# A change to a kernel

A Trainium2 kernel in Tile. Each change is traced through the code before it is run; then its result is given, and at the end why.

## The inputs

From the reference program:

~~~python
D_MODEL = 1024
BATCH = 1
SEQ = 1024
DEPTH = 1
D_MIX = D_MODEL
HEAD_DIM = 64
D_ATTN = D_MIX // 2
N_Q_HEADS = D_ATTN // HEAD_DIM
N_KV_HEADS = 2
Q_PER_KV = N_Q_HEADS // N_KV_HEADS
WINDOW = 128
BLOCK = WINDOW
D_SSM = D_MIX - D_ATTN
SSM_GROUP = 16
N_SSM_GROUPS = D_SSM // SSM_GROUP
STATE = 64
D_KV = N_KV_HEADS * HEAD_DIM
D_IN = D_ATTN + 2 * D_KV + D_SSM
D_FF = ((8 * D_MODEL // 3 + 127) // 128) * 128
N_MOD = 9
EPS = 1e-6
kernel_name = "hybrid_swa_sinks_s5_macaron_sandwich_adaln"
~~~

The reference program's inputs, by name, type and shape:

~~~text
x: float32 [1, 1024, 1024]
c: float32 [1, 1024]
w_ada: float32 [1, 1024, 9216]
b_ada: float32 [1, 9216]
g_pre_ff1: float32 [1, 1024]
g_post_ff1: float32 [1, 1024]
w1_gate: float32 [1, 1024, 2816]
w1_up: float32 [1, 1024, 2816]
w1_down: float32 [1, 2816, 1024]
g_pre_mix: float32 [1, 1024]
g_post_mix: float32 [1, 1024]
w_in: float32 [1, 1024, 1280]
attn_sinks: float32 [1, 8]
ssm_a_re: float32 [1, 32, 64]
ssm_a_im: float32 [1, 32, 64]
ssm_log_step: float32 [1, 32]
ssm_b_re: float32 [1, 32, 64, 16]
ssm_b_im: float32 [1, 32, 64, 16]
ssm_c_re: float32 [1, 32, 16, 64]
ssm_c_im: float32 [1, 32, 16, 64]
ssm_d: float32 [1, 512]
ssm_w_glu: float32 [1, 512, 512]
ssm_b_glu: float32 [1, 512]
g_attn_out: float32 [1, 512]
g_ssm_out: float32 [1, 512]
w_out: float32 [1, 1024, 1024]
g_pre_ff2: float32 [1, 1024]
g_post_ff2: float32 [1, 1024]
w2_gate: float32 [1, 1024, 2816]
w2_up: float32 [1, 1024, 2816]
w2_down: float32 [1, 2816, 1024]
~~~

## The kernel

This version passes the check below. Parts that the changes do not touch are left out, as marked.

~~~python
from contextlib import ExitStack
import numpy as np
import concourse.bass as bass
import concourse.tile as tile
from concourse import mybir
from concourse.masks import make_identity
from concourse._compat import with_exitstack
F32 = mybir.dt.float32
F32R = mybir.dt.float32r
I32 = mybir.dt.int32
AF = mybir.ActivationFunctionType
ALU = mybir.AluOpType
MUL, ADD, SUB, MAX, MIN = ALU.mult, ALU.add, ALU.subtract, ALU.max, ALU.min
P = 128
D = 1024
NK = 8
NT = 8
# ... lines 18 to 22 left out
NEG = -1.0e30
@with_exitstack
def tile_layer(ctx: ExitStack, tc: tile.TileContext, a: dict, out: bass.AP, stage: str = "all"):
    nc = tc.nc
    pe, act, dve, pool, sp = nc.tensor, nc.scalar, nc.vector, nc.gpsimd, nc.sync
    cp = ctx.enter_context(tc.tile_pool(name="consts", bufs=1))
    sb = ctx.enter_context(tc.tile_pool(name="slots", bufs=1))
    sm = ctx.enter_context(tc.tile_pool(name="small", bufs=4))
    ps = ctx.enter_context(tc.tile_pool(name="banks", bufs=1, space=bass.MemoryType.PSUM))
    dr = ctx.enter_context(tc.tile_pool(name="dram", bufs=1, space=bass.MemoryType.DRAM))
    uid = [0]
    def slot(tag, shape, dt=F32):
        uid[0] += 1
        return sb.tile([P] + list(shape), dt, tag=tag, name=f"{tag}_{uid[0]}")
    def bank(tag, shape=(512,)):
        uid[0] += 1
        return ps.tile([P] + list(shape), F32, tag=tag, name=f"{tag}_{uid[0]}")
    def small(n, name):
        uid[0] += 1
        return sm.tile([P, n], F32, tag=f"s_{name}_{n}", name=f"s{uid[0]}")
    class Rot:
        def __init__(self, *tags):
            self.tags, self.i = tags, 0
        def __call__(self):
            t = self.tags[self.i % len(self.tags)]
            self.i += 1
            return t
    def names(c, *idx):
        return tuple(f"{c}{i}" for i in idx)
    def split(hi, lo, src, eng=dve):
        act.copy(hi, src)
        eng.tensor_tensor(lo, src, hi.bitcast(F32), op=SUB)
# ... lines 55 to 59 left out
    def pinned(f, *args, hold=True):
        traced = nc.cur_bb.bb.instructions
        n = len(traced)
        r = f(*args)
        for i in list(traced[n:]):
            prev = last_of.get(i.engine)
            if prev is not None:
                tc.add_manual_dep(
                    i, prev.name, mybir.DependencyInfo(mybir.DependencyClass.NoSync, mybir.DependencyReason.DATA),
                    reason="pinned",
                )
            if hold:
                last_of[i.engine] = i
        return r
# ... lines 74 to 77 left out
    ones = cp.tile([P, 2], F32, name="ones")
# ... lines 79 to 83 left out
    r8 = cp.tile([P, 16], F32, name="r8")
    rstd_a, rstd_s, ss_a = (cp.tile([P, 8], F32, name=x) for x in ("rstd_a", "rstd_s", "ss_a"))
# ... lines 86 to 102 left out
    e_d = dr.tile([4, P, 4, 2, P], F32, name="e_d")
    f_d = dr.tile([4, P, 2, 4, P], F32, name="f_d")
    tw_d = dr.tile([4, P, 2, 512], F32, name="tw_d")
# ... lines 106 to 115 left out
    def rstd_of(ss, n, count):
        v = small(n, "rsv")
        dve.tensor_scalar(v, ss, 1.0 / count, EPS, op0=MUL, op1=ADD)
        return rsqrt(v, n)
    def row_rstd(src, junk):
        ss = small(1, "ss")
        act.activation(junk, src, AF.Square, accum_out=ss)
# ... lines 123 to 140 left out
    def gate_store(n):
        pt = bank(tr_rot(), [P])
# ... lines 143 to 145 left out
    def scale_cols(n, v, ks=slice(0, 8)):
# ... lines 147 to 151 left out
    def turned(xs, b, scale=None):
        pt = bank(tr_rot(), [4, P])
# ... lines 154 to 161 left out
    def to_hf(t, xs, hf, *ns, scale=None):
        for b, n in enumerate(ns):
            pt = turned(xs, b, scale)
            for kk in range(4):
                k = 4 * b + kk
                dst = hf[k][:, t * P : (t + 1) * P]
# ... lines 168 to 181 left out
    def to_mix(t, xs, stage, b, i):
        pt = turned(xs, b)
        for kk in range(4):
            k = 4 * b + kk
            dst, src = by_j(stage[k], 16 * i, 16), pt[:, kk, :].rearrange("p (j l) -> p j l", j=8)
# ... lines 187 to 191 left out
    def to_mix_four(k, f, hm, rot):
        pt = bank(f"b{4 + k % 4}", [4, P])
        for t in range(4):
            pe.transpose(pt[:, t, :], f[t][:, k * P : (k + 1) * P], ident)
        stage = slot(rot(), [512])
        dst = stage.rearrange("p (j t l) -> p t j l", j=8, t=4)
# ... lines 198 to 207 left out
    def epilogue(n, t, f, grow, x_tag, j_tag, g_tag, normed, eng=dve):
# ... lines 209 to 211 left out
        eng.tensor_tensor(g, f, grow, op=MUL)
# ... lines 213 to 217 left out
    def epilogue_four(n, f, grow, junks, x_tags, junk_tag, normed):
        halves = slice(0, 512), slice(512, D)
        ss = small(8, "ss4")
        X = {}
        def part(h, t):
# ... lines 223 to 248 left out
    def epilogue_half(n, t, f, grow, x_tag, j_tag, normed):
# ... lines 250 to 253 left out
        lo, hi = halves
# ... lines 255 to 273 left out
    class Weights:
# ... lines 275 to 283 left out
        def load(self, u, c):
            if u >= NF or (u, c) in self.raw:
                return
            r = slot(self.r_rot(), [2, 512])
            sp.dma_start(r, self.w[u // 2, u % 2, c])
            self.raw[u, c] = r
            self.state.setdefault(u, {})
# ... lines 291 to 303 left out
        def sum(self, n):
# ... lines 305 to 310 left out
            r0, r1, st = self.raw[u, 0], self.raw[u, 1], self.state[u]
# ... lines 312 to 322 left out
        def conv(self, upto):
            while self.n < min(upto, len(self.seq)):
                u, m = self.seq[self.n]
                self.sum(self.n)
                op = slot(self.w_rot(), [2, 512], F32R)
                split(op[:, 0], op[:, 1], self.src.pop(self.n))
                self.ops[u, m] = op
                self.n += 1
                if m == "4":
                    for i in range(2):
                        self.load(u + 2, i)
                self.sum(self.n)
    A_OF = {"1": "a11", "2": "a12", "3": "s4", "4": "a22", "5": "s1", "6": "s2", "7": "s3"}
    class GateUp:
# ... lines 337 to 389 left out
        def sums(self, pair, dst):
            a11, a12, a21, a22 = (self.st[i] for i in ((0, 0), (0, 1), (1, 0), (1, 1)))
            s1, s2, s3, s4 = dst
# ... lines 393 to 395 left out
        def rest(self, hook, pin):
# ... lines 397 to 399 left out
            def step(u, m):
                op, x = wt.ops.pop((u, m)), self.A[A_OF[m]]
                st = U.setdefault(u, {})
                opens = m in "152"
                if opens:
                    st["b", CHAIN[m]] = bank(self.pb_rot())
                pb = st["b", CHAIN[m]]
                for k in range(4):
                    wk = op[:, :, k * P : (k + 1) * P]
                    mm3(pb, wk[:, 0], wk[:, 1], x[k][:, 0], x[k][:, 1], opens and k == 0, k == 3, m in "6743")
                def done(r, f, src, dst):
                    if u % 2 == 0:
                        act.activation(dst, src, AF.Silu)
                        st[r, f] = dst
                    else:
                        s = U[u - 1][r, f]
                        dve.tensor_tensor(s, s, src, op=MUL)
                        self.result(u // 2, r, f, s)
                def new(key):
                    st[key] = slot(o_rot(), [512])
                    return st[key]
                def add(dst):
                    dve.tensor_tensor(dst, dst, pb, op=ADD)
                    return dst
                if m == "1":
                    act.copy(new("c11"), pb)
                elif m == "5":
                    act.copy(new("c22"), pb)
                elif m == "6":
                    act.copy(new("c12"), pb)
                elif m == "2":
                    done(0, 0, add(st["c11"]), st["c11"])
                elif m == "7":
                    done(1, 1, add(st["c22"]), st["c22"])
                elif m == "3":
                    done(0, 1, add(st["c12"]), st["c12"])
                elif m == "4":
                    done(1, 0, pb, new("c21") if u % 2 == 0 else None)
                    if u % 2:
                        self.sums(u // 2, [st["c11"], st["c22"], st["c12"], slot(o_rot(), [512])])
            for i, (u, m) in enumerate(wt.seq):
                pin(wt.conv, i + 3)
                pin(step, u, m)
# ... lines 443 to 447 left out
    def down(n, wd, then, hook, last):
# ... lines 449 to 451 left out
        raw_rots = [Rot(*names("a", 20, 21, 22, 23)), Rot(*names("a", 11, 12, 13, 14, 15, 27)), Rot(*names("h", *range(6)))]
        a_rot, w_rot, piece_rot = Rot(*names("r", 0, 1, 2, 3)), Rot(*names("w", 0, 1, 2, 3)), Rot("t0", "t1")
        last_rot = Rot("a27", "w0", "w1", "r1")
        t1s, pb = {}, {}
        pieces = [(t, c, min(4, NH_F - c)) for t in range(4) for c in range(0, NH_F, 4)]
        state = {"load": 0, "sum": 0, "conv": 0, "lload": 0, "lconv": 0}
        def upto(key, n_, most, f):
            while state[key] < min(n_, most):
                f(state[key])
                state[key] += 1
        def load(s):
            m, i = PRODUCTS[s // NH_F], s % NH_F
            g = slot(raw_rots[0 if s < 4 else 1 if m != "7" else 2](), [512])
            sp.dma_start(g, g_d[i, int(m) - 1])
            raw[s] = g
            if m in "12":
                c = int(m) - 1
                if c == 0:
                    L[i] = slot(f"a{i}", [2, 512])
                tc.keep_in_program_order(sp.dma_start(L[i][:, c], wd[i, c, :, 0]))
            if LAG <= s < 2 * NH_F + LAG:
                c, i = divmod(s - LAG, NH_F)
                if c == 0:
                    R[i] = slot(f"a{16 + i}", [2, 512])
                tc.keep_in_program_order(sp.dma_start(R[i][:, c], wd[i, c, :, 1]))
        def sums(s):
            m, i = PRODUCTS[s // NH_F], s % NH_F
            k = s - NH_F - LAG
            if 0 <= k < NH_F:
                dve.tensor_tensor(R[k][:, 0], R[k][:, 1], R[k][:, 0], op=SUB)
            if m == "6":
                dve.tensor_tensor(L[i][:, 0], L[i][:, 0], R[i][:, 0], op=ADD)
            elif m == "5":
                t1s[i] = slot(piece_rot(), [512])
                dve.tensor_tensor(t1s[i], R[i][:, 1], L[i][:, 0], op=SUB)
            elif m == "3":
                dve.tensor_tensor(L[i][:, 1], L[i][:, 1], L[i][:, 0], op=SUB)
        def conv(s):
            m, i = PRODUCTS[s // NH_F], s % NH_F
            upto("load", s + 1, ns, load)
            upto("sum", s + 1, ns, sums)
            src = t1s.pop(i) if m == "5" else {"1": L, "2": L, "6": L, "3": R, "7": R}[m][i][:, m in "23"]
            g = raw.pop(s)
            x, w = slot(a_rot(), [2, 512], F32R), slot(w_rot(), [2, 512], F32R)
            split(x[:, 0], x[:, 1], g)
            split(w[:, 0], w[:, 1], src)
            ops[s] = (x, w)
            upto("load", s + 7 if s > 3 else s + 5, ns, load)
        def last_load(s):
            t, c, nc_ = pieces[s]
            g = slot(piece_rot(), [nc_, P])
            sp.dma_start(g, g_d[c : c + nc_, 3, :, t * P : (t + 1) * P].rearrange("i p t -> p i t"))
            last_raw[s] = g
        def last_conv(s):
            upto("lload", s + 1, len(pieces), last_load)
            g = last_raw.pop(s)
            x = slot(last_rot(), [2, pieces[s][2], P], F32R)
            split(x[:, 0], x[:, 1], g)
            last_ops[s] = x
            upto("lload", s + 3, len(pieces), last_load)
        f = [None] * NT
        lo, hi = slice(0, 512), slice(512, D)
        on_first, on_both = epilogue_four(
            n, f, lambda: grow, Rot("h6", "h7"), names("a", 11, 12, 13, 14), "a15", then is not None)
        for s in range(ns):
            m, i = PRODUCTS[s // NH_F], s % NH_F
            upto("conv", s + 3, ns, conv)
            x, w = ops.pop(s)
            goes_on = m in "673"
            if i == 0 and not goes_on:
                pb[BANK_OF[m]] = [bank(f"b{BANK_OF[m] + t}") for t in range(4)]
            pbs = pb[BANK_OF[m]]
            for t in range(4):
                tk = slice(t * P, (t + 1) * P)
# ... lines 526 to 528 left out
            if m == "7":
                late_ops[i] = slot(f"a{16 + i}", [2, 512], F32R)
                split(late_ops[i][:, 0], late_ops[i][:, 1], L[i][:, 1])
                for _ in range(2 if i < 6 else 1):
                    if on_both:
                        on_both.pop(0)()
                if i == NH_F - 3:
                    upto("lload", 2, len(pieces), last_load)
                if i >= NH_F - 2:
                    upto("lconv", i - NH_F + 3, len(pieces), last_conv)
            if s == 2 * NH_F:
                grow = load_row(n, "c0")
            if m == "5" and i % 2 and on_first:
                on_first.pop(0)()
            if i < NH_F - 1:
                continue
            for t in range(4):
                if m == "1":
                    f[4 + t] = slot(f"q{4 + t}", [D])
                    act.copy(f[4 + t][:, lo], pbs[t])
                elif m == "2":
                    f[t] = slot(f"q{t}", [D])
                    dve.tensor_tensor(f[t][:, lo], f[4 + t][:, lo], pbs[t], op=ADD)
                elif m == "6":
                    act.copy(f[t][:, hi], pbs[t])
                elif m == "5":
                    act.copy(f[4 + t][:, hi], pbs[t])
                elif m == "3":
                    dve.tensor_tensor(f[t][:, hi], f[t][:, hi], pbs[t], op=ADD)
                elif m == "7":
                    dve.tensor_tensor(f[4 + t][:, hi], f[4 + t][:, hi], pbs[t], op=ADD)
        for g in on_both:
            g()
        todo = [] if then is None else then(f, 0)
        for s, (t, c, nc_) in enumerate(pieces):
            upto("lconv", s + 3, len(pieces), last_conv)
            x = last_ops.pop(s)
            if c == 0:
                y = f[4 + t]
                tags = (("r0", "q0", "q1", "q0")[t], ("r3", "q2", "q3", "q2")[t])
                finish = epilogue_half(n, 4 + t, y, grow, *tags, then is not None)
            for i in range(nc_):
                w = late_ops[c + i]
                mm3(pb[0][t], x[:, 0, i], x[:, 1, i], w[:, 0], w[:, 1], False, c + i == NH_F - 1, True)
            if c + nc_ == NH_F:
                finish(pb[0][t])
                if then is not None:
                    todo.extend(then(f, 4 + t))
            for _ in range(3 if s < 3 else 1):
                if todo:
                    todo.pop(0)()
# ... lines 580 to 586 stand in the diff
            self.items, self.r_rot, self.ahead = items, r_rot, ahead
            self.raw, self.ready, self.i = {}, {}, 0
        def load(self, upto):
            while self.i < min(upto, len(self.items)):
                ap, shape = self.items[self.i][:2]
                r = slot(self.r_rot(), shape)
                sp.dma_start(r, ap)
                self.raw[self.i] = r
                self.i += 1
        def conv(self, i):
            if i >= len(self.items) or i in self.ready:
                return
            self.load(i + 1)
            ap, shape, th, tl, *gain = self.items[i]
            hi, lo = slot(th, shape, F32R), slot(tl, shape, F32R)
            r = self.raw.pop(i)
            if gain:
                act.activation(hi, r, AF.Identity, scale=gain[0])
                dve.scalar_tensor_tensor(lo, r, gain[0], hi.bitcast(F32), op0=MUL, op1=SUB)
            else:
                split(hi, lo, r)
            self.ready[i] = (hi, lo)
            self.load(i + 1 + self.ahead)
        def get(self, i):
            self.conv(i)
            return self.ready.pop(i)
    QKV = (0, 2, 1, 3, 4, 5)
    def mix_streams():
        sets = [("w2", "w3"), ("w0", "w1"), ("q4", "q3"), ("q0", "q1"), ("q2", "q5"), ("q6", "q7")]
        ins = [(a["w_qkv"][i], [NK, P], *sets[j]) for j, i in enumerate(QKV)]
        us = [(a["w_u"][i], [2, 512], f"q{2 * i}", f"q{2 * i + 1}") for i in range(4)]
        outs = [("a24", "a25"), ("a26", "a27"), ("w0", "w1"), ("w2", "w3")]
        outs2 = outs[:2] + [("a0", "a1"), ("a2", "a3")]
# ... lines 620 to 626 stand in the diff
        kT, vT = slot("a16", [D]), slot("a17", [D])
        qT = [slot(f"a{18 + m}", [D]) for m in range(4)]
        v_hi, v_lo = slot("a22", [NT, P], F32R), slot("a23", [NT, P], F32R)
# ... lines 630 to 640 stand in the diff
                pt = bank(mb(), [4, P])
                for k in range(4):
                    t = 4 * hf + k
                    pe.transpose(pt[:, k, :], vT[:, t * P : (t + 1) * P], ident)
                split(v_hi[:, 4 * hf : 4 * hf + 4, :], v_lo[:, 4 * hf : 4 * hf + 4, :], pt)
        gate_ada, gate_raw = list(range(40, 48)), []
        gate_rot = Rot(*names("a", 24, 25, 26, 27))
        def gate_load(n_):
            while gate_ada and len(gate_raw) < n_:
                j = gate_ada.pop(0)
                w = slot(gate_rot(), [D])
                sp.dma_start(w, a["w_ada"][j])
                gate_raw.append((j, w))
        for j, i in enumerate(QKV):
            wq[i] = st.get(j)
            st.conv(j + 1)
            project(i, 0)
            if todo and j < 2:
                for f in todo[: 4 if j == 0 else None]:
                    pinned(f)
                todo = todo[4:]
        gate_load(4)
        project(0, 1)
        def gate_columns():
            gate_c = load_c(sp)
            for j in range(40, 48):
                ada_block(*gate_raw.pop(0), gate_c)
                gate_load(4)
            gate_row(1, 5, False)
        pinned(gate_columns, hold=False)
        project(1, 1)
        gate_store(1)
        bias = [slot(t, [4, 256]) for t in ("a24", "a25")]
# ... lines 674 to 680 stand in the diff
            pr = {4 * kv + m: p2[m // 2][:, kv, m % 2] for kv in range(2) for m in range(4)}
            mx = small(8, "mx")
            ks = slice((2 - nk) * P, 256)
            for mp in range(2):
                pb = [bank(mb(), [2, 256]) for _ in range(2)]
                for m in (2 * mp, 2 * mp + 1):
                    for kv in range(2):
                        rows = slice(64 * kv, 64 * kv + 64)
                        pe.matmul(
                            pb[kv][:, m % 2, ks],
                            qT[m][rows, t * P : (t + 1) * P],
                            kT[rows, (t + 1 - nk) * P : (t + 1) * P],
                            start=True,
                            stop=True,
                        )
                for kv in range(2):
                    for m in (2 * mp, 2 * mp + 1):
                        hd = 4 * kv + m
                        dve.tensor_tensor_reduce(
# ... lines 700 to 716 stand in the diff
            A[t] = {}
            for kv in range(2):
                for b in range(2 - nk, 2):
                    pt = bank(mb(), [4, P])
                    for m in range(4):
                        pe.transpose(pt[:, m, :], pr[4 * kv + m][:, b * P : (b + 1) * P], ident)
                    A[t][kv, b] = ph, pl = slot(o_rot(), [512], F32R), slot(o_rot(), [512], F32R)
                    split(ph, pl, pt.rearrange("p m q -> p (m q)"))
        def at_values(t):
            nk = 1 if t == 0 else 2
            pr = A.pop(t)
            tk = slice(t * P, (t + 1) * P)
            sq = slot("t0", [4, P])
            for kv in range(2):
                rows = slice(64 * kv, 64 * kv + 64)
                po = bank(mb(), [4, P])
                for b in range(2 - nk, 2):
                    vb = t - 1 + b
                    mm3(po.rearrange("p m q -> p (m q)"), v_hi[:, vb, :], v_lo[:, vb, :], *pr[kv, b], b == 2 - nk, b == 1)
# ... lines 736 to 765 stand in the diff
            for k in range(NK):
                hh, hl = (hk(k, lo)[:, j * P : (j + 1) * P] for lo in range(2))
                wh, wl = (w[:, k % 2, :] for w in wu[k // 2])
# ... lines 769 to 828 stand in the diff
            hh = slot(("a8", "a9")[q % 2], [2, 4, P])
# ... lines 830 to 846 stand in the diff
                    pe.matmul(py[gp][:, g, :], ug[q][:, gr, :], b["t"][:, gr, :], start=True, stop=False)
                for ri in range(2):
                    for gp in range(2):
                        rows = slice(64 * gp, 64 * gp + 64)
# ... lines 851 to 859 stand in the diff
                act.copy(dst, pt.rearrange("p i (t l) -> p t i l", t=8))
        y_hl = {}
        def y_split(q):
            y_hl[q] = tuple(slot(t, [D], F32R) for t in names("q", *((0, 2), (4, 6), (1, 3), (5, 7))[q]))
# ... lines 864 to 924 stand in the diff
        for m in range(4):
            gh, gl = late.get(4 + m)
            for hf in range(2):
                tk = slice(hf * 512, hf * 512 + 512)
                pb = bank(mb())
                for k in range(4):
                    mm3(pb, gh[:, k, :], gl[:, k, :], y_hl[k][0][:, tk], y_hl[k][1][:, tk], k == 0, k == 3)
                y2 = slot(y_rot(), [512])
                act.activation(y2, pb, AF.Sigmoid, bias=b_glu[:, m : m + 1])
                dve.tensor_tensor(y2, y2, y_t[m][:, tk], op=MUL)
                split(mix_s[m][0][:, tk], mix_s[m][1][:, tk], y2)
                if m == 0:
                    act.activation(sqs[:, tk], y2, AF.Square)
                else:
                    s2 = slot(s_rot(), [512])
                    act.activation(s2, y2, AF.Square)
                    dve.tensor_tensor(sqs[:, tk], sqs[:, tk], s2, op=ADD)
            if m < 2:
                late.conv(6 + m)
            shares.conv(m)
        wo = [shares.get(i) for i in range(4)]
        grow = load_row(1, "a12")
        hf = [slot(f"q{k}", [D]) for k in range(NK)]
        g2 = start(hf)
        wt = g2.wt
        halves = slice(0, 512), slice(512, D)
        j_rot = Rot(*names("h", 4, 5, 6, 7))
        X, S = {}, {}
        def share(t):
            tk = slice(t * P, (t + 1) * P)
            pbs = [bank(f"b{(2 * t + dh) % 6}") for dh in range(2)]
            for dk, pb in zip(halves, pbs):
                for m in range(4):
                    mm3(pb, mix_s[m][0][:, tk], mix_s[m][1][:, tk], wo[m][0][:, dk], wo[m][1][:, dk], m == 0, m == 3)
            if t == 0:
                pc = bank(tr_rot(), [8])
                for i in range(NT):
                    pe.matmul(pc[:, i : i + 1], sqs[:, i * P : (i + 1) * P], ones[:, 0:1], start=True, stop=True)
                dve.tensor_copy(rstd_s, rstd_of(pc, 8, 512))
            X[t] = slot(("a10", "a11", "a13")[t % 3], [D])
            sp.dma_start(X[t], x_d[1][t])
            if t % 2 == 0:
                S[t // 2] = small(4, "s4"), small(2, "ssn2")
            ss = S[t // 2][0]
            for dh, (dk, pb) in enumerate(zip(halves, pbs)):
                f = acc[t][:, dk]
                dve.scalar_tensor_tensor(f, pb, rstd_s[:, t : t + 1], f, op0=MUL, op1=ADD)
                i = 2 * dh + t % 2
                act.activation(slot(j_rot(), [512]), f, AF.Square, accum_out=ss[:, i : i + 1])
            dve.tensor_tensor(acc[t], acc[t], grow, op=MUL)
        def joined(p):
            ss, sn = S[p]
            dve.tensor_tensor(ss[:, 0:2], ss[:, 0:2], ss[:, 2:4], op=ADD)
            r = rstd_of(ss[:, 0:2], 2, D)
            for i in range(2):
                t = 2 * p + i
                dve.scalar_tensor_tensor(X[t], acc[t], r[:, i : i + 1], X[t], op0=MUL, op1=ADD)
                sp.dma_start(x_d[2][t], X[t])
                act.activation(acc[t], X[t], AF.Square, accum_out=sn[:, i : i + 1])
            r = rstd_of(sn, 2, D)
            for i in range(2):
                t = 2 * p + i
                act.activation(acc[t], X[t], AF.Identity, scale=r[:, i : i + 1])
        def turn(c, k):
            pt = bank(tr_rot(), [4, P])
            for i in range(4):
                pe.transpose(pt[:, i, :], acc[4 * c + i][:, k * P : (k + 1) * P], ident)
            act.activation(
                g2.q(c, k // 4, k % 4), pt.rearrange("p t q -> p (t q)"), AF.Identity,
                scale=gsc[:, 2, k : k + 1], bias=mod(6)[:, k : k + 1],
# ... lines 995 to 1005 left out
        wt.load(0, 0)
# ... lines 1007 to 1012 left out
        if stage == "mix":
# ... lines 1014 to 1025 left out
    def prep_phases():
        spr = ctx.enter_context(tc.tile_pool(name="ssm", bufs=1))
        V = {}
# ... lines 1029 to 1032 left out
        def exp_(dst, x):
# ... lines 1034 to 1036 left out
            dve.tensor_scalar(n, n, BIG, None, op0=SUB)
# ... lines 1038 to 1043 left out
            dve.tensor_scalar(m, m, BIG, None, op0=SUB)
            dve.tensor_tensor(n, n, m, op=SUB)
# ... lines 1046 to 1048 left out
            dve.tensor_tensor(dst, q, n, op=MUL)
        def step_base():
            sp.dma_start(T("par", (3, 16)), a["ssm_p"])
# ... lines 1052 to 1058 left out
            V["u1"] = q2[:, 768:832].rearrange("p (g w) -> p g w", g=16)
            V["u2"] = q2[:, 832:896].rearrange("p (g w) -> p g w", g=16)
            sp.dma_start(V["bc"], a["ssm_bc"])
            sp.dma_start(V["cv"], a["k_iota"].partition_broadcast(P))
            sp.dma_start(T("delta", (16,)), a["k_delta"])
# ... lines 1064 to 1072 left out
            dve.tensor_tensor(r8, rr, rr, op=MUL)
            dve.tensor_tensor(r8, r8, r8, op=MUL)
            dve.tensor_tensor(r8, r8, r8, op=MUL)
# ... lines 1076 to 1078 left out
            dve.tensor_scalar(n, n, BIG, None, op0=SUB)
# ... lines 1080 to 1089 left out
            dve.tensor_scalar(n, n, BIG, None, op0=SUB)
            dve.tensor_tensor(f8, f8, n, op=SUB)
            dve.tensor_scalar(fh, f8, 3072.0, None, op0=ADD)
            dve.tensor_scalar(fh, fh, 3072.0, None, op0=SUB)
            dve.tensor_tensor(fl, f8, fh, op=SUB)
            sn, cs = T("sn"), T("cs")
            act.activation(sn, rd, AF.Sin)
            dve.scalar_tensor_tensor(t1, rd, -1.0, rd, op0=MUL, op1=MIN)
            act.activation(cs, t1, AF.Sin, bias=V["hpi"][:, 0:1])
            yield
            pw = V["pw"]
            pr, pi = pw[:, 0], pw[:, 1]
            dve.memset(pr[:, :, 0], 1.0)
            dve.memset(pi[:, :, 0], 0.0)
            dve.tensor_tensor(pr[:, :, 1], rr, cs, op=MUL)
            dve.tensor_tensor(pi[:, :, 1], rr, sn, op=MUL)
            u1, u2 = V["u1"], V["u2"]
# ... lines 1107 to 1158 left out
        def step_e(q):
            gs = slice(4 * q, 4 * q + 4)
            G = {}
            def compute():
# ... lines 1163 to 1166 left out
                pr, pi = (rv[:, i, gs, :].unsqueeze(3).broadcast_to(sh) for i in range(2))
                br, bi = (bb[:, i, gs, :].unsqueeze(2).broadcast_to(sh) for i in range(2))
                cmul(gr, gi, pr, pi, br, bi, tm, False)
            def products():
                et = slot("c0", [4, 2, P])
                for ri, g in enumerate(G["g"]):
                    pt = bank(tr_rot(), [4, P])
# ... lines 1174 to 1178 left out
        def step_f(q):
            gs = slice(4 * q, 4 * q + 4)
            G = {}
            def compute():
# ... lines 1183 to 1187 left out
                pr, pi = (pw[:, i, gs, :].unsqueeze(3).broadcast_to(sh) for i in range(2))
# ... lines 1189 to 1200 left out
            def products():
# ... lines 1202 to 1212 left out
                ks = slot("c0", [P])
# ... lines 1214 to 1217 left out
        TW = {}
        def tw_angles(q):
            at = slot(("q3", "q5")[q % 2], [2, 4, P])
# ... lines 1221 to 1224 left out
        def tw_turns(q):
            at, n = TW[q]
# ... lines 1227 to 1232 left out
        def tw_store(q):
            at, n = TW.pop(q)
            ang = at[:, 0]
            act.activation(n, ang, AF.Abs)
            tw = slot("c0", [2, 4, P])
# ... lines 1238 to 1253 left out
    hf = [slot(f"q{k}", [D]) for k in range(NK)]
    w1 = Weights(a["w1_gu"], names("a", 4, 5, 6, 7), dve)
# ... lines 1256 to 1281 left out
    def squares(c, *ts, eng=act):
        for t in ts:
            acc = ss[c][:, t : t + 1]
# ... lines 1285 to 1295 left out
    def turn_in(c, k, diags, b):
        pt = bank(f"b{b}", [4, P])
# ... lines 1298 to 1305 left out
    def opening():
        for h in range(2):
            pc = bank(f"b{h}")
# ... lines 1309 to 1314 left out
        squares(0, 0, 1, eng=dve)
# ... lines 1316 to 1352 left out
        for k in range(4):
            g1.first_part(1, 0, k, (0,))
            if k % 2:
                for i in (k - 1, k):
                    pt = turn_in(1, 4 + i, diags, 6 + i % 2)
# ... lines 1358 to 1424 left out
    ins, us, late, shares = mix_streams()
    hm = [[], []]
    stages = {}
    def to_mix_(f, t):
# ... lines 1429 to 1434 left out
        stage = stages.setdefault(ts[0], [])
# ... lines 1436 to 1464 left out
    if stage in ("u", "ypre"):
# ... lines 1466 to 1488 left out
def layout(i):
# ... lines 1490 to 1509 left out
    wo = g["w_out"][0]
# ... lines 1511 to 1525 left out
    bias = np.where((dist >= 0) & (dist < P), -slope[:, None, None] * dist, NEG)
# ... lines 1527 to 1544 left out
~~~

## The check

Each version is built for the chip and then run in the instruction-level simulator with its race detector on. The run must end, and the outputs must be finite and agree with the reference within bounds. A version can fail by a data race, a semaphore race, a deadlock, NaN or inf, wrong values, a read of memory that it has not written, or a refusal by the build. The simulator fills memory that was never written with NaN and refuses most reads of bytes that still belong to an earlier tile. Tile gives a tile its slot at its first write; tiles of one tag take their slots in the order in which the code first writes them, while other ready work may be reordered; a deadlock over slots is found when the kernel is built. The race detector takes semaphore waits and drains, with what follows from them, as order. Queue order serves between TensorE's matmuls and transposes, except in the row-tile case below; on another engine it does not order a compute instruction's write after an earlier compute instruction's read, whatever the distance. It also counts as data races, when nothing orders them, two engines on one PSUM bank and 32-partition quadrant, reads included; two matmuls from different row tiles of one tiling mode into one bank and quadrant; and two Pool instructions in which different Q7 cores both read or both write the same 16 partitions, the cores being counted from each operand's start partition. A wait on an engine's compute instruction covers its earlier compute instructions. Most reads of SBUF or PSUM bytes last written under another tensor's name are refused, padding included.

## Change 1, to the kernel above

~~~diff
--- before.py
+++ after.py
@@ -580,7 +580,6 @@
             if s == 4:
                 last()
         return todo
-    AT = (1, 1, 0, 1, 0, 1, 0, 1, 0, 1, 0, 1)
     mb = Rot(*names("b", *range(8)))
     class Stream:
         def __init__(self, items, r_rot, ahead):
@@ -620,7 +619,7 @@
         late = [(a["w_out"][i], [D], *outs[i], g_attn[:, i : i + 1]) for i in range(4)]
         late += [(a["w_glu"][i], [4, P], f"h{4 + 2 * (i % 2)}", f"h{5 + 2 * (i % 2)}") for i in range(4)]
         shares = [(a["w_out"][4 + i], [D], *outs2[i], g_ssm[:, i : i + 1]) for i in range(4)]
-        return Stream(ins, Rot(*names("r", 2, 3, 0)), 2), Stream(us, Rot("w2", "w3"), 1), Stream(late, Rot("a14", "a15", "a14", "a15", "r0", "a9", "r0", "a9"), 1), Stream(shares, Rot(*names("w", 0, 1, 2, 3)), 3)
+        return Stream(ins, Rot(*names("r", 2, 3, 0)), 2), Stream(us, Rot("w2", "w3"), 1), Stream(late, Rot("a18", "a19", "a20", "a21", "r0", "a9", "r0", "a9"), 1), Stream(shares, Rot(*names("w", 0, 1, 2, 3)), 3)
     def mix(hm, st, st_u, late, shares, todo, start):
         def hk(k, lo):
             return hm[lo][k]
@@ -630,11 +629,15 @@
         dsts = [kT, vT] + qT
         wq = {}
         def project(i, hf):
+            project_out(i, hf, project_in(i, hf))
+        def project_in(i, hf):
             wh, wl = wq[i]
             pb = bank(mb(), [8, 64])
             for k in range(NK):
                 xh, xl = (hk(k, lo).rearrange("p (j c) -> p j c", j=8)[:, :, 64 * hf : 64 * hf + 64] for lo in range(2))
                 mm3(pb, wh[:, k, :], wl[:, k, :], xh, xl, k == 0, k == NK - 1)
+            return pb
+        def project_out(i, hf, pb):
             blocks = dsts[i][:, 512 * hf : 512 * hf + 512].rearrange("p (t j l) -> p t j l", t=4, j=8)
             act.mul(blocks, pb.rearrange("p j (t l) -> p t j l", t=4), 0.125 if i >= 2 else 1.0)
             if i == 1:
@@ -674,7 +677,7 @@
         for i in range(2):
             sp.dma_start(bias[i], a["k_bias"][:, 4 * i : 4 * i + 4, :])
         ag = [slot(f"r{m}", [D]) for m in range(4)]
-        A = {}
+        A, E, SQ = {}, {}, {}
         def at_scores(t):
             nk = 1 if t == 0 else 2
             p2 = [slot(x, [2, 2, 256]) for x in (("a26", "a27"), ("a17", "c0"))[t % 2]]
@@ -700,17 +703,29 @@
                             pr[hd][:, ks], pb[kv][:, m % 2, ks], bias[kv][:, m, ks], 1.0, sink[:, hd : hd + 1],
                             ADD, MAX, mx[:, hd : hd + 1],
                         )
-            nm, sm_, es = small(8, "nm"), small(8, "sum"), small(8, "es")
+            nm, es = small(8, "nm"), small(8, "es")
             dve.tensor_scalar(nm, mx, -1.0, None, op0=MUL)
             dve.tensor_tensor(es, sink, mx, op=SUB)
+            A[t], E[t] = pr, (nm, es)
+        def at_exp(t):
+            nk = 1 if t == 0 else 2
+            ks = slice((2 - nk) * P, 256)
+            nm, es = E[t]
+            sm_ = small(8, "sum")
             act.activation(es, es, AF.Exp)
             for hd in range(NH):
-                act.activation(pr[hd][:, ks], pr[hd][:, ks], AF.Exp, bias=nm[:, hd : hd + 1], accum_out=sm_[:, hd : hd + 1])
+                p = A[t][hd][:, ks]
+                act.activation(p, p, AF.Exp, bias=nm[:, hd : hd + 1], accum_out=sm_[:, hd : hd + 1])
+            E[t] = sm_, es
+        def at_norm(t):
+            nk = 1 if t == 0 else 2
+            ks = slice((2 - nk) * P, 256)
+            sm_, es = E.pop(t)
             dve.tensor_tensor(sm_, sm_, es, op=ADD)
             dve.reciprocal(sm_, sm_)
             for hd in range(NH):
-                dve.tensor_scalar(pr[hd][:, ks], pr[hd][:, ks], sm_[:, hd : hd + 1], None, op0=MUL)
-            A[t] = pr
+                p = A[t][hd][:, ks]
+                dve.tensor_scalar(p, p, sm_[:, hd : hd + 1], None, op0=MUL)
         def at_turn(t):
             nk = 1 if t == 0 else 2
             pr = A.pop(t)
@@ -736,30 +751,31 @@
                 act.activation(sq[rows], po[rows], AF.Square)
                 for m in range(4):
                     act.copy(ag[m][rows, tk], po[rows, m, :])
+            SQ[t] = sq
+        def at_squares(t):
             s1 = slot("t1", [P])
-            dve.tensor_reduce(s1, sq.rearrange("p m q -> p q m"), op=ADD, axis=mybir.AxisListType.X)
+            dve.tensor_reduce(s1, SQ[t].rearrange("p m q -> p q m"), op=ADD, axis=mybir.AxisListType.X)
+            SQ[t] = s1
+        def at_sum(t):
             pc = bank(mb(), [2])
-            pe.matmul(pc[:, 0:1], s1, ones[:, 0:1], start=True, stop=True)
+            pe.matmul(pc[:, 0:1], SQ.pop(t), ones[:, 0:1], start=True, stop=True)
             dve.tensor_copy(ss_a[:, t : t + 1], pc[:, 0:1])
-        def ss_load(q):
-            e = slot(f"q{q % 2}", [4, 2, P])
-            tw = slot(f"q{2 + q % 2}", [2, 512])
+        B = {}
+        def ss_load(q, part):
+            if part == 0:
+                e = slot("c0" if q == 0 else f"q{q % 2}", [4, 2, P])
+                tw = slot("a17" if q == 0 else f"q{2 + q % 2}", [2, 512])
+                sp.dma_start(e, e_d[q])
+                sp.dma_start(tw, tw_d[q])
+                B[q] = dict(e=e, tw=tw)
+                return
             f = slot(f"q{4 + q % 2}", [2, 4, P])
             tt = slot(f"q{6 + q % 2}", [8, P])
-            sp.dma_start(e, e_d[q])
-            sp.dma_start(tw, tw_d[q])
             for j in range(8):
                 src = kp_d[q * P : (q + 1) * P, 112 - 16 * j : 240 - 16 * j].rearrange("(g h) w -> h g w", g=8)
                 sp.dma_start(tt[16 * j : 16 * j + 16], src)
             sp.dma_start(f, f_d[q])
-            B[q] = dict(e=e, tw=tw, f=f, t=tt)
-        def at(n):
-            if 3 <= n < NT + 3:
-                at_values(n - 3)
-            if 2 <= n < NT + 2:
-                at_turn(n - 2)
-            if n < NT:
-                at_scores(n)
+            B[q].update(f=f, t=tt)
         wu, un = [], []
         def project_u(j):
             pb = bank(mb())
@@ -769,60 +785,85 @@
                 pe.matmul(pb, hh, wh, start=k == 0, stop=False)
                 pe.matmul(pb, hh, wl, start=False, stop=False)
                 pe.matmul(pb, hl, wh, start=False, stop=k == NK - 1)
+            return pb
+        def u_out(j, pb):
             for q in range(4):
                 act.copy(un[q][:, :, j, :], pb[:, q * P : (q + 1) * P].rearrange("p (g h) -> p g h", g=8))
-        n = 0
-        for s in range(12):
+        mix_tags = (("a16", "a18"), ("a19", "a22"), ("a23", "a14"), ("a15", "a20"))
+        wo, mix_a = [], [[], []]
+        def mix_split(m):
+            hi, lo = (slot(t, [D], F32R) for t in mix_tags[m])
+            split(hi, lo, ag[m])
+            mix_a[0].append(hi)
+            mix_a[1].append(lo)
+        def step(s):
+            if 2 <= s < NT + 2:
+                at_turn(s - 2)
+            if s < NT:
+                at_scores(s)
+            if 3 <= s < NT + 3:
+                at_values(s - 3)
+            if s == 4:
+                wu.extend(st_u.get(i) for i in range(4))
+                un.extend(slot(t, [8, 8, 16]) for t in names("w", 0, 1, 2, 3))
+            if 4 <= s < NT + 4:
+                at_sum(s - 4)
+            if 1 <= s < NT + 1:
+                at_norm(s - 1)
+            if 3 <= s < NT + 3:
+                at_squares(s - 3)
+            if s == 8:
+                late.load(4)
+            if s in (9, 10):
+                wo.append(late.get(s - 9))
+            if s == 9:
+                ss_load(0, 0)
+            if s == 11:
+                dve.tensor_copy(rstd_a, rstd_of(ss_a, 8, 512))
+                mix_split(0)
+                mix_split(1)
             if s < 4:
-                if s == 0:
-                    st_u.load(2)
-                project((5, 3, 4, 2)[s], 1)
-                if s >= 1:
-                    st_u.conv(s - 1)
+                i = (5, 3, 4, 2)[s]
+                pb = project_in(i, 1)
             else:
-                if s == 4:
-                    wu.extend(st_u.get(i) for i in range(4))
-                    un.extend(slot(t, [8, 8, 16]) for t in names("w", 0, 1, 2, 3))
-                project_u(s - 4)
-            if AT[s]:
-                at(n)
-                n += 1
-        B = {}
-        ss_load(0)
-        ug = []
-        for q in range(4):
+                pb = project_u(s - 4)
+            if s < NT:
+                at_exp(s)
+            if s < 4:
+                project_out(i, 1, pb)
+                st_u.conv(s - 1) if s >= 1 else st_u.load(2)
+            else:
+                u_out(s - 4, pb)
+        y_t, ug, W, PP = [], [], [], {}
+        def u_turn(q):
             u = slot(f"a{q}", [8, P])
             for b in range(2):
-                pt = bank(mb(), [4, P])
+                pt = bank(f"b{2 * q + b}", [4, P])
                 for g in range(4):
                     pe.transpose(pt[:, g, :], un[q][:, 4 * b + g].rearrange("p j h -> p (j h)"), ident)
                 act.copy(u[:, 4 * b : 4 * b + 4, :], pt)
             ug.append(u)
-        if stage == "u":
-            for q in range(4):
-                sp.dma_start(out[q], ug[q].rearrange("p g c -> p (g c)"))
-            return None
-        y_t = [slot(f"a{10 + q}", [D]) for q in range(4)]
-        W = [slot(t, [2, 512]) for t in names("a", 4, 5, 6)]
-        def ss_state(q):
+        def ss_in(q):
             b = B[q]
-            pp = [bank(mb(), [4, P]) for _ in range(2)]
+            PP[q] = pp = [bank(f"b{2 * (q % 2) + i}", [4, P]) for i in range(2)]
             for g in range(4):
                 for gp in range(2):
                     rows = slice(64 * gp, 64 * gp + 64)
                     for ri in range(2):
                         pe.matmul(pp[ri][rows, g, :], b["e"][:, g, ri, rows], ug[q][:, 2 * g + gp, :], start=True, stop=True)
+        def ss_state(q):
+            b = B[q]
             cs, sn = b["tw"][:, 0], b["tw"][:, 1]
-            ir, ii = (p_.rearrange("p g c -> p (g c)") for p_ in pp)
+            ir, ii = (p_.rearrange("p g c -> p (g c)") for p_ in PP.pop(q))
             w1, w2, w3, w4, w5, w6 = (x[:, i] for x in W for i in range(2))
             dc = w5.rearrange("p (g c) -> p g c", g=4)
-            pool.tensor_copy(dc, r8[:, 4 * q : 4 * q + 4].unsqueeze(2).broadcast_to([P, 4, P]))
-            pool.memset(dc[:, :, 0], 0.0)
             dve.tensor_tensor(w1, ir, cs, op=MUL)
             dve.tensor_tensor(w2, ii, sn, op=MUL)
-            dve.tensor_tensor(w1, w1, w2, op=ADD)
             dve.tensor_tensor(w3, ii, cs, op=MUL)
             dve.tensor_tensor(w4, ir, sn, op=MUL)
+            act.copy(dc, r8[:, 4 * q : 4 * q + 4].unsqueeze(2).broadcast_to([P, 4, P]))
+            pool.memset(dc[:, :, 0], 0.0)
+            dve.tensor_tensor(w1, w1, w2, op=ADD)
             dve.tensor_tensor(w3, w3, w4, op=SUB)
             dve.tensor_tensor_scan(w2, w5, w1, 0.0, op0=MUL, op1=ADD)
             dve.tensor_tensor_scan(w4, w5, w3, 0.0, op0=MUL, op1=ADD)
@@ -830,17 +871,17 @@
             hr, hi = hh[:, 0], hh[:, 1]
             def v3(x):
                 return x.rearrange("p (g c) -> p g c", g=4)[:, :, 0 : P - 1]
-            for dst, (p0, p1), op in ((hr, (cs, sn), SUB), (hi, (sn, cs), ADD)):
-                eng, u1, u3 = (dve, w1, w3) if dst is hr else (pool, w5, w6)
-                eng.tensor_tensor(u1, w2, p0, op=MUL)
-                eng.tensor_tensor(u3, w4, p1, op=MUL)
-                eng.tensor_tensor(dst[:, :, 1:P], v3(u1), v3(u3), op=op)
+            for dst, (p0, p1), op, (u1, u3) in ((hr, (cs, sn), SUB, (w1, w3)), (hi, (sn, cs), ADD, (w5, w6))):
                 pool.memset(dst[:, :, 0], 0.0)
+                dve.tensor_tensor(u1, w2, p0, op=MUL)
+                dve.tensor_tensor(u3, w4, p1, op=MUL)
+                dve.tensor_tensor(dst[:, :, 1:P], v3(u1), v3(u3), op=op)
             b["h"] = (hr, hi)
+        Y = {}
         def ss_out(q):
             b = B.pop(q)
-            yn = slot("a7", [8, P])
-            py = [bank(mb(), [4, P]) for _ in range(2)]
+            Y[q] = yn = slot("a7", [8, P])
+            py = [bank(f"b{6 + i}", [4, P]) for i in range(2)]
             for g in range(4):
                 for gp in range(2):
                     gr = 2 * g + gp
@@ -851,9 +892,12 @@
                         pe.matmul(py[gp][:, g, :], b["h"][ri][rows, g, :], b["f"][rows, ri, g, :], start=False, stop=ri == 1)
             for gp in range(2):
                 dst = yn.rearrange("p i (g b h) -> p b g i h", g=4, b=2)[:, gp]
-                act.activation(dst, py[gp].rearrange("p g (i h) -> p g i h", i=8), AF.Copy if stage == "ypre" else AF.Gelu_apprx_tanh)
+                act.activation(dst, py[gp].rearrange("p g (i h) -> p g i h", i=8), AF.Gelu_apprx_tanh)
+        def ss_turn(q):
+            yn = Y.pop(q)
+            y_t.append(slot(f"a{10 + q}", [D]))
             for ih in range(2):
-                pt = bank(mb(), [4, P])
+                pt = bank(f"b{6 + ih}", [4, P])
                 for i in range(4):
                     pe.transpose(pt[:, i, :], yn[:, 4 * ih + i, :], ident)
                 dst = y_t[q].rearrange("p (t i l) -> p t i l", t=8, i=8)[:, :, 4 * ih : 4 * ih + 4, :]
@@ -864,61 +908,65 @@
             split(*y_hl[q], y_t[q])
         acc = []
         def out_a(t):
-            acc.append(slot(("r1", "r2", "r3", "a8", "c0", "a4", "a5", "a6")[t], [D]))
+            acc.append(slot(("r1", "r2", "r3", "c0", "a4", "a5", "a6", "a8")[t], [D]))
             tk = slice(t * P, (t + 1) * P)
             for dh in range(2):
                 dk = slice(dh * 512, dh * 512 + 512)
-                pb = bank(mb())
+                pb = bank(f"b{4 + dh}")
                 for m in range(4):
                     mm3(pb, mix_a[0][m][:, tk], mix_a[1][m][:, tk], wo[m][0][:, dk], wo[m][1][:, dk], m == 0, m == 3)
-                dve.tensor_scalar(acc[t][:, dk], pb, rstd_a[:, t : t + 1], None, op0=MUL)
-        wo, mix_a = [], []
-        def more(n):
-            if n < NT + 3:
-                at(n)
-            if n == NT + 2:
-                late.load(1)
-                dve.tensor_copy(rstd_a, rstd_of(ss_a, 8, 512))
-                mix_a.extend([slot(f"a{16 + 4 * i + m}", [D], F32R) for m in range(4)] for i in range(2))
-                for m in range(4):
-                    split(mix_a[0][m], mix_a[1][m], ag[m])
-                wo.extend(late.get(i) for i in range(4))
-            return n + 1
-        ss_load(1)
-        n = more(n)
-        ss_state(0)
-        n = more(n)
-        ss_state(1)
-        n = more(n)
-        ss_out(0)
-        ss_load(2)
-        n = more(n)
-        ss_state(2)
-        n = more(n)
-        ss_out(1)
-        ss_load(3)
-        while n < NT + 3:
-            n = more(n)
-        ss_state(3)
-        out_a(0)
-        out_a(1)
-        ss_out(2)
-        y_split(0)
-        y_split(1)
-        out_a(2)
-        out_a(3)
-        ss_out(3)
-        for t in range(4, 8):
-            out_a(t)
-        y_split(2)
-        y_split(3)
+                act.mul(acc[t][:, dk], pb, rstd_a[:, t : t + 1])
+        def middle():
+            for s in range(12):
+                step(s)
+            W.extend(slot(t, [2, 512]) for t in names("a", 4, 5, 6))
+            ss_load(1, 0)
+            ss_load(0, 1)
+            ss_load(2, 0)
+            ss_load(1, 1)
+            u_turn(0)
+            u_turn(1)
+            wo.append(late.get(2))
+            ss_in(0)
+            mix_split(2)
+            u_turn(2)
+            u_turn(3)
+            wo.append(late.get(3))
+            mix_split(3)
+            ss_in(1)
+            ss_state(0)
+            out_a(0)
+            ss_state(1)
+            out_a(1)
+            ss_in(2)
+            ss_out(0)
+            ss_load(3, 0)
+            ss_load(2, 1)
+            ss_state(2)
+            out_a(2)
+            ss_turn(0)
+            ss_in(3)
+            ss_out(1)
+            ss_load(3, 1)
+            ss_state(3)
+            out_a(3)
+            ss_turn(1)
+            y_split(0)
+            ss_out(2)
+            out_a(4)
+            ss_turn(2)
+            y_split(1)
+            ss_out(3)
+            out_a(5)
+            ss_turn(3)
+            y_split(2)
+            out_a(6)
+            y_split(3)
+            out_a(7)
+        pinned(middle)
         shares.load(4)
         late.conv(4)
         late.conv(5)
-        if stage == "ypre":
-            for q in range(4):
-                sp.dma_start(out[q], y_t[q])
-            return None
         mix_s = [[slot(f"a{16 + 2 * m + i}", [D], F32R) for i in range(2)] for m in range(4)]
         sqs = slot("a7", [D])
         y_rot, s_rot = Rot("t0", "t1", "h0", "h1"), Rot("h2", "h3")
~~~

### Trace

Step 1. The diff, hunk by hunk.
- `AT` is removed.
- The raw rotation of `late` becomes a18, a19, a20, a21, r0, a9, r0, a9.
- `project` splits into `project_in` (PE, one bank) and `project_out` (ACT). `E` and `SQ` are added.
- Softmax splits into `at_scores`, `at_exp` and `at_norm`. `at_values` splits into values, `at_squares` (t1) and `at_sum` (a bank).
- `ss_load` has two parts, with q=0 in c0 and a17.
- `step(s)` replaces `at(n)`. The order is turn(s-2), scores(s), values(s-3), sum, norm, squares, late loads, projection, exp.
- The state phase uses fixed banks b0 to b7, and `dc` is copied on ACT. The second half of the rotation moves from Pool to DVE.
- `ss_turn` is new, `acc` tags are reordered, `mix_tags` is new, and `out_a` scales on ACT.
- `middle()` runs everything under `pinned`.

Step 2. Does `late.load(4)` at s=8 overwrite live queries in a18 to a21? `qT` is last read by `at_scores(7)` at s=7, which is traced earlier. `late.get(0)` at s=9 writes a24/a25, whose bias was last read at s=7. `late.get(1)` at s=10 writes a26/a27. Those hold `p2` of t=6, last read by `at_turn(6)` at s=8. All three close.

Step 3. `mix_split(0)` and `mix_split(1)` run at s=11 and write a16, a18, a19, a22.
- a16 is `kT`, last read at s=7. a18 and a19 are raw items, read at s=9 and s=10.
- a22 is `v_hi`, last read by `at_values(7)` at s=10.
- `mix_split(2)` writes a23 and a14 after the last `project_u`. `mix_split(3)` writes a15 and a20 after `late.get(2)` consumed a20.
- `late.get(2)` takes w0/w1 after `u_turn(0)` and `u_turn(1)` read `un[0]` and `un[1]`. `late.get(3)` takes w2/w3 after the other two.

Step 4. The weights `us`: at s=1 `project_in(3,1)` reads q0/q1, and `st_u.conv(0)` then writes them. At s=2 q2 and q3 are written after product 4. At s=3 q4 and q5 are written, and `get(3)` at s=4 takes q6/q7, free since s=0. Scores of t=4 need the second half of `qT`, which steps 0 to 3 produce. This is in order.

Step 5. Does moving the exp break `p2`? Scores of t write the `p2` pair that t-2 used. `at_turn(s-2)` stands before `at_scores(s)`, so its transposes are the last reads. `A[t]` is set in scores, normalised at t+1 and turned at t+2, where the order turn(s-2) then norm(s-1) touches different t. This closes.

Step 6. Now the turned probabilities. `A[t][kv, b] = ph, pl = slot(o_rot(), ...), slot(o_rot(), ...)` takes 4 tiles at t=0 and 8 at every later t. They are read in `at_values(t)`. The old `at(n)` ran `at_values(n - 3)` before `at_turn(n - 2)`, so tile set t was dead before set t+1 was written. The new `step` runs `at_turn(s - 2)` first and `at_values(s - 3)` third. Question: are 16 different slots available?

Step 7. The definition of `o_rot` is left out, but the printed tags bound it.
- At s=4 the `a` tags carry the mix input and a16 to a27 the keys, values, queries, bias and `p2`. q0 to q7 hold `wu`, the w tags `un`, the r tags `ag`, c0/a17 `p2`, and t0/t1 the squares.
- What remains of the printed names is h0 to h7, eight tags, matching eight tiles per turn.
- Could there be eight more 2 KiB tags? a0 to a27 are 28 x 4096 = 114688 bytes. The q tags are 32768, r 16384, w 16384, h 16384, t0/t1 4096 and c0 4096.
- The sum is 204800 bytes, or 200 KiB, before the constants, `small` and `ssm` pools. The Trainium skill's SBUF page gives about 208 KiB usable, 212992 bytes. Another 16384 would be 221184, which does not fit.
So `o_rot` cannot supply 16 slots beside the live tiles, and a period of eight fits.

Step 8. Run it, with o_rot at relative positions 0 to 7.
- s=2: turn(0) takes 0 to 3.
- s=3: turn(1) takes 4 to 7, then 0 to 3. Its third split waits for values(0), kv=0. The `mb` count in this step is 4 for turn and 4 for scores, so values(0) gets the banks of turn(1)'s first two `pt`. Those splits went to 4 to 7 and are finished. PE can run values(0), which frees 0 to 3. Step 3 gets through.
- s=4: turn(2) takes 4 to 7, then 0 to 3. Its first split writes 4 and 5, which hold set 1 for kv=0, b=0. Their readers are the `mm3` calls of `at_values(1)`, later in this same step.

Step 9. Can `at_values(1)` run ahead? Its `po` is the ninth bank after turn(2)'s first `pt`: four for turn, four for scores, then `po`. With eight banks in `mb`, that is the same bank.
- `po` needs the first `pt` released, which needs its `split` done.
- `split` needs slot 4.
- Slot 4 needs the `mm3` into `po`.
The cycle is closed: each waits for the next. `pinned(middle)` also fixes each engine's order, so ACT and DVE hold at this split and nothing later on those queues can get around it. Tags are first written in code order, which excludes swapping `po` before `pt` even without the pin.

Step 10. Remaining places, briefly.
- `pool.memset` of `dc` follows `act.copy` on the same tile and gets a tracked dependency.
- In `ss_state` both PSUM inputs sit one per DVE instruction (`ir, cs`, `ii, sn`), which is legal.
- `act.mul` of a bank by a [P, 1] scale into SBUF is legal for ACT.
- `ss_load(0, 0)` at s=9 writes c0 and a17. These held `p2` of t=7, last read by `at_turn(7)` at s=9, earlier in that step.
- `ss_out` and `ss_turn` share b6/b7 in succession and are evacuated between uses.

Step 11. Weighing. The only fault found is the slot and bank cycle at s=4. It holds on every schedule and is met when the kernel is built, before any run. It rests on `o_rot` having a period of eight; that line is unprinted, but the printed names left over in step 7 make it likely. The forecast is a deadlock over slots between `at_turn(2)` and `at_values(1)`.

Verdict before the run: it deadlocks (chance of passing: 10 in 100).

### Result

The version deadlocked.

~~~text
DeadlockException: Deadlock detected!
Tile a18_1248_7511 (needed by I-7512, InstDMACopy from kernel.py::592) is waiting for a slot of tag 'a18' of pool 'slots' (bufs=1); all of that tag's slots are held by a18_988_6144.
Tile h3_1114_6864 (needed by I-6866, InstTensorCopy from kernel.py::53) is waiting for a slot of tag 'h3' of pool 'slots' (bufs=1); all of that tag's slots are held by h3_1084_6728.
Tile b6_1135_6923 (needed by I-6924, InstMatmult from kernel.py::56) is waiting for a slot of tag 'b6' of pool 'banks' (bufs=1); all of that tag's slots are held by b6_1113_6859.
If the tiles on a line above must be live at the same time, raise bufs= for their tag or give some of them another tag.
  line 1589, in kernel: with tile.TileContext(nc, schedule_with_timeline_sim=True) as tc:
~~~

## Trying a fix

Step 9 of the trace found it, at s=4. `h3_1114` is the first `ph` of `at_turn(2)`, and `h3_1084` is that of `at_turn(1)`. `b6_1135` is the first `po` of `at_values(1)`, waiting for `pt` `b6_1113`. `a18_1248` is `late.load(4)`, waiting behind them for `qT[0]`.

~~~diff
--- before.py
+++ after.py
@@ -798,10 +798,10 @@
             mix_a[1].append(lo)
         def step(s):
+            if 3 <= s < NT + 3:
+                at_values(s - 3)
             if 2 <= s < NT + 2:
                 at_turn(s - 2)
             if s < NT:
                 at_scores(s)
-            if 3 <= s < NT + 3:
-                at_values(s - 3)
             if s == 4:
                 wu.extend(st_u.get(i) for i in range(4))
~~~

With `at_values(s - 3)` first, the last reads of one turned set stand before the first writes of the next, so at most eight tiles are live. Each step's `mb` banks are also evacuated before their reuse in code order, which `pinned` follows. `t0` and `t1` still alternate correctly, and no tile is added. The remaining risk is a second fault later on, likely in left-out users of the tags that `acc` now takes in another order. Chance of passing: 77 in 100.

The patched version passed the check.

The run bears out the order of `at_values(s - 3)` and `at_turn(s - 2)`; the patched version was not run on a chip. The patch cures the fault and gives up `at_turn` and `at_scores` ahead of the values on PE's queue, the rest of the change staying. "`t0` and `t1` still alternate correctly" is false: `sq` always takes `t0` and `s1` always `t1`. The risk named rests on left-out lines and did not show.

## Why change 1 failed

The deciding rule is Tile's slot rule: with `bufs=1`, a new tile needs the readers of the old tile done, and, as the check states, tiles of one tag are first written in code order. Before the change, `at(n)` called `at_values(n - 3)` ahead of `at_turn(n - 2)`, so each turned set was read before the next was written. Moving `at_norm` and `at_sum` is not what made the cycle.

On a chip. The build stops while the instructions are being ordered, so no program exists and nothing reaches a chip.

The trace in hindsight. The forecast was right. Steps 8 and 9 decided it, and both hold: "Its first split writes 4 and 5" and `po` as "the ninth bank", with the first `pt` counted as the first. Step 7 rested on the left-out `o_rot` and on the unprinted place of the mix input. The message supports its period of eight: the first `ph` of set 1 and that of set 2, eight tiles apart, have one tag. Step 8's claim that step 3 gets through also agrees, since the reported holder belongs to set 1. The a14 and a15 parts of step 3 rest on left-out lines too. The patched version, which leaves the state-phase lines of step 10 as they are, passed.

To carry over. When a change reorders pipeline stages that share rotating tags, count tiles and banks from each new writer to the last reader of the old tile; if that reader comes later in code and needs something that only the waiting writer can release, such as the bank its own copy must empty, the stages form a cycle.
